# A change to a kernel

A Trainium2 kernel in raw Bass. Each change is traced through the code before it is run; then its result is given, and at the end why.

## The inputs

From the reference program:

~~~python
D_MODEL = 1024
BATCH = 1
SEQ = 1024
DEPTH = 1
DEC_BATCH = 1
DEC_SEQ = 512
PAST_LEN = 128
D_FF = 2816
N_HEADS_A = 8
N_KV_A = 2
HEAD_DIM_A = 64
GROUP_A = N_HEADS_A // N_KV_A
WINDOW = 128
BLOCK = 128
N_HEADS_B = 8
Q_LORA = 256
KV_LORA = 128
NOPE_B = 64
ROPE_B = 32
QK_DIM_B = NOPE_B + ROPE_B
V_DIM_B = 64
ROPE_THETA = 10000.0
EPS = 1e-6
A_Q = N_HEADS_A * HEAD_DIM_A
A_KV = N_KV_A * HEAD_DIM_A
IN_WIDTH = A_Q + 2 * A_KV + Q_LORA + KV_LORA + ROPE_B
MIX_WIDTH = N_HEADS_A * HEAD_DIM_A + N_HEADS_B * V_DIM_B
N_MOD = 9
kernel_name = "hymba_swa_mla_macaron_adaln_encoder"
_drawn_inputs = setup_inputs
def setup_inputs(seed: int = 0) -> dict:
    key = jax.random.key(seed)
    ks = jax.random.split(key, 32)
    f32 = jnp.float32
    def nrm(k, shape, std):
        return jax.random.normal(k, shape, f32) * std
    def gain(k, dim):
        return 1.0 + 0.02 * jax.random.normal(k, (DEPTH, dim), f32)
    L = DEPTH
    return {
        "x_prompt": nrm(ks[0], (BATCH, SEQ, D_MODEL), 1.0),
        "x_sample": nrm(ks[1], (DEC_BATCH, DEC_SEQ, D_MODEL), 1.0),
        "c_prompt": nrm(ks[2], (BATCH, D_MODEL), 1.0),
        "c_sample": nrm(ks[3], (DEC_BATCH, D_MODEL), 1.0),
        "ada_w": nrm(ks[4], (L, D_MODEL, N_MOD * D_MODEL), D_MODEL ** -0.5),
        "ada_b": nrm(ks[5], (L, N_MOD * D_MODEL), 0.02),
        "ffn1_norm": gain(ks[6], D_MODEL),
        "ffn1_wg": nrm(ks[7], (L, D_MODEL, D_FF), D_MODEL ** -0.5),
        "ffn1_wu": nrm(ks[8], (L, D_MODEL, D_FF), D_MODEL ** -0.5),
        "ffn1_wd": nrm(ks[9], (L, D_FF, D_MODEL), D_FF ** -0.5),
        "mix_norm": gain(ks[10], D_MODEL),
        "w_in": nrm(ks[11], (L, D_MODEL, IN_WIDTH), D_MODEL ** -0.5),
        "swa_q_norm": gain(ks[12], HEAD_DIM_A),
        "swa_k_norm": gain(ks[13], HEAD_DIM_A),
        "swa_sink": nrm(ks[14], (L, N_HEADS_A), 0.5),
        "mla_q_lora_norm": gain(ks[15], Q_LORA),
        "mla_w_uq": nrm(ks[16], (L, Q_LORA, N_HEADS_B * QK_DIM_B), Q_LORA ** -0.5),
        "mla_kv_lora_norm": gain(ks[17], KV_LORA),
        "mla_w_ukv": nrm(ks[18], (L, KV_LORA, N_HEADS_B * (NOPE_B + V_DIM_B)), KV_LORA ** -0.5),
        "mla_q_norm": gain(ks[19], QK_DIM_B),
        "mla_k_norm": gain(ks[20], QK_DIM_B),
        "w_out": nrm(ks[21], (L, MIX_WIDTH, D_MODEL), MIX_WIDTH ** -0.5),
        "ffn2_norm": gain(ks[22], D_MODEL),
        "ffn2_wg": nrm(ks[23], (L, D_MODEL, D_FF), D_MODEL ** -0.5),
        "ffn2_wu": nrm(ks[24], (L, D_MODEL, D_FF), D_MODEL ** -0.5),
        "ffn2_wd": nrm(ks[25], (L, D_FF, D_MODEL), D_FF ** -0.5),
        "final_norm": gain(ks[26], D_MODEL),
    }
def setup_inputs(seed=0):
    import zlib
    import numpy as np
    out = dict(_drawn_inputs(seed))
    spreads = {}
    factors = {'ffn1_norm': 6.682,
     'mix_norm': 8.0,
     'swa_q_norm': 8.0,
     'swa_k_norm': 8.0,
     'swa_sink': 8.0,
     'mla_q_lora_norm': 8.0,
     'mla_kv_lora_norm': 8.0,
     'mla_q_norm': 8.0,
     'mla_k_norm': 8.0,
     'ffn2_norm': 7.522,
     'final_norm': 2.823}
    for name, (base, spread) in spreads.items():
        noise = np.random.default_rng([zlib.crc32(name.encode()), seed]).standard_normal(out[name].shape)
        drawn = base * np.exp(spread * noise) if base else spread * noise
        out[name] = __import__('jax').numpy.asarray(drawn.astype(out[name].dtype))
    for name, factor in factors.items():
        out[name] = (out[name] * factor).astype(out[name].dtype)
    return out
~~~

## The kernel

This version passes the check below. Parts that the changes do not touch are left out, as marked.

~~~python
from contextlib import ExitStack
import concourse.bass as bass
import numpy as np
from concourse import mybir
F32 = mybir.dt.float32
F32R = mybir.dt.float32r
BF16 = mybir.dt.bfloat16
ALU = mybir.AluOpType
ACT = mybir.ActivationFunctionType
AX_X = mybir.AxisListType.X
P = 128
D = 1024
# ... lines 13 to 16 left out
NCH = TOK // CH
# ... lines 18 to 49 left out
def build(nc, io):
    with ExitStack() as ctx:
# ... lines 52 to 152 left out
        z_sb, z_sq, sw_hl, qb_sb, kb_sb = placed(HW + 37888, [
            ("z_sb", [P, W_IN], F32), ("z_sq", [P, 5 * P], F32), ("sw_hl", [P, 2, 5 * P], F32R),
            ("qb_sb", [P, HB, QKB], F32), ("kb_sb", [P, HB, QKB], F32)])
# ... lines 156 to 168 left out
        x_sqm, = placed(HW + 37888, [("x_sqm", [P, 2, 2, TOK], F32)])
# ... lines 170 to 215 left out
        sq_used = sem("sq_used")
        sq_paired = sem("sq_paired")
        root_ready = sem("root_ready")
# ... lines 219 to 279 left out
        ones_set = sem("ones_set")
        va_written, sw_written, vb_written = sem("va_written"), sem("sw_written"), sem("vb_written")
# ... lines 282 to 303 left out
        def first_round(f, it):
            return f == 0 and isinstance(it, int) and it == 0
        def gu_order(f, it):
            if first_round(f, it):
                return [(n, c) for c in range(NCH) for n in range(2)] + [(n, c) for n in (2, 3) for c in range(NCH)]
            if f == 1 and isinstance(it, int) and it == 0:
# ... lines 310 to 329 left out
        def last_round(it):
            return isinstance(it, int) and it == NPAIR - 1
# ... lines 332 to 340 left out
        def ffn_loads(sp, f):
# ... lines 342 to 344 left out
            def body(it, ada):
                for n in range(UNITS):
# ... lines 347 to 354 left out
                    if n == 1 and f == 0 and isinstance(it, int) and it == 0:
# ... lines 356 to 387 left out
        def ffn_split_lo(pool, f):
            base = f * PER_FFN
            def body(it, ada):
                for n in range(UNITS):
                    pool.wait_ge(w_hi_ready, it * UNITS + (base + n + 1))
                    pool.tensor_tensor(W_lo[:, n % WS, :], raw[:, n % RS, :], W_hi[:, n % WS, :].bitcast(F32),
                                       ALU.subtract).then_inc(w_ready, 1)
            ffn_rounds(pool, f, body)
        def three_pass(pe, out, w_hi, w_lo, m_hi, m_lo, first, last):
            pe.matmul(out, w_hi, m_hi, start=first, stop=False)
            pe.matmul(out, w_hi, m_lo, start=False, stop=False)
            return pe.matmul(out, w_lo, m_hi, start=False, stop=last)
        def ada_reduce(pe, it):
            pe.wait_ge(acc_done, it * (NCH * KD) + DS)
            pe.wait_ge(ada_chain, ada_unit(it, ADA_PER - 1) * ADA_N + 3 * ADA_N)
            for j in range(P // QB):
                mm = pe.matmul(PS[j * QB:(j + 1) * QB, 6, 0:2 * ADA_PER], fold[:, :],
                               ada_part[:, :, :, j].rearrange("p r s -> p (r s)"), start=True, stop=True)
            mm.then_inc(ada_red, 1)
        def first_pairs(pe):
            for n in range(2):
                pe.wait_ge(w_ready, n + 1 + RS)
            for c in range(NCH):
                col = slice(c * CH, (c + 1) * CH)
                pe.wait_ge(silu_done, c + 1)
                pe.wait_ge(hid_ready, c + 1)
                if c == 1:
                    pe.wait_ge(ada_kept, 6)
                for k in range(KD):
                    pe.wait_ge(h_ready, (c + 1) * KD + k + 1)
                    w = slice(k * P, (k + 1) * P)
                    for n in range(2):
                        mm = three_pass(pe, PS[:, 3 * n + c, :], W_hi[:, n, w], W_lo[:, n, w],
                                        H_hi[:, k, col], H_lo[:, k, col], k == 0, k == KD - 1)
                        if k == KD - 1:
                            mm.then_inc(ffn_steps, 1)
            ada_turn(pe, 4)
            ada_turn(pe, 5)
        def ffn_pe(pe, f):
            def body(it, ada):
                if first_round(f, it):
                    first_pairs(pe)
                for n, c in gu_order(f, it):
                    if first_round(f, it) and n < 2:
                        continue
                    t, role = n // 2, n % 2
                    pe.wait_ge(w_ready, it * UNITS + (f * PER_FFN + n + 1 + RS))
                    if n == 0:
                        pe.wait_ge(h_ready, (f * NCH + c + 2) * KD)
                    pe.wait_ge((silu_done, hid_ready)[role], it * 6 + (f * FT * NCH + t * NCH + c + 1))
                    for k in range(KD):
                        col = slice(c * CH, (c + 1) * CH)
                        w = slice(k * P, (k + 1) * P)
                        mm = three_pass(pe, PS[:, 3 * role + c, :], W_hi[:, n % WS, w], W_lo[:, n % WS, w],
                                        H_hi[:, k, col], H_lo[:, k, col], k == 0, k == KD - 1)
                    mm.then_inc(ffn_steps, 1)
                    if ada and n * NCH + c == ADA_AT:
                        ada_reduce(pe, it)
                    if f == 1 and isinstance(it, int) and it == 0 and (n, c) == (0, 0):
                        sums_pe(pe, 2, NCH - 1, 1)
                for t in range(2):
                    pe.wait_ge(w_ready, it * UNITS + (f * PER_FFN + 5 + t + RS))
                if ada:
                    pe.wait_ge(ada_mod_kept, it)
                for c in range(NCH):
                    pe.wait_ge(hid_ready, it * 6 + (f * FT * NCH + NCH + c + 1 + 3))
                    for m in range(KD):
                        i = c * KD + m
                        pe.wait_ge(acc_done, it * (NCH * KD) + (f * NPAIR * NCH * KD + i + 1))
                        for t in range(2):
                            w = slice(m * P, (m + 1) * P)
                            col = slice(c * CH, (c + 1) * CH)
                            mm = three_pass(pe, PS[:, 6 + i % DS, :], W_hi[:, 1 + t, w], W_lo[:, 1 + t, w],
                                            hid_hi[:, t, col], hid_lo[:, t, col], t == 0, t == 1)
                        mm.then_inc(ffn_steps, 1)
                        if f == 0 and last_round(it) and c > 0 and m in (3, 6):
# ... lines 464 to 471 stand in the diff
            ffn_rounds(pe, f, body)
        def hid_silu(act, f, it, t, c):
            act.wait_ge(ffn_steps, gu_step(f, it, 2 * t, c))
            act.activation(hid_g[:, t, c * CH:(c + 1) * CH], PS[:, c, :], ACT.Silu).then_inc(silu_done, 1)
        def hid_high(act, f, it, t, c):
            i = t * NCH + c
            act.wait_ge(prod_done, it * 6 + (f * FT * NCH + i + 1 + 3))
            if i == 0:
                act.wait_ge(ffn_steps, pair_start(f, it))
            act.activation(hid_hi[:, t, c * CH:(c + 1) * CH], PS[:, 3 + c, :], ACT.Copy).then_inc(hid_hi_done, 1)
        def ffn_act(act, f):
            def body(it, ada):
                for n in range(4):
                    if n == 3 and not first_round(f, it) or not isinstance(it, int) or it > 0:
                        ffn_split_hi(act, f, it, n)
                for t in range(2):
                    for c in range(NCH + 1):
                        if c < NCH:
                            hid_silu(act, f, it, t, c)
                        if first_round(f, it) and t == 0 and c == 2:
                            ffn_split_hi(act, 0, 0, 3)
                        if c > 0:
                            hid_high(act, f, it, t, c - 1)
                    if t == 0:
                        ffn_split_hi(act, f, it, 4)
                        ffn_split_hi(act, f, it, 5)
                if f == 0 and last_round(it):
                    mix_weight_hi(act, range(4))
                    sums_act(act, 1, 0)
                    mix_weight_hi(act, range(4, N_MW))
                    root_act(act, 1, 0)
                    sums_act(act, 1, 1)
                    act.wait_ge(gate_ready, 2)
                    act_h(act, 0)
# ... lines 506 to 512 stand in the diff
            out = PS[:, 6, 0:2 * ADA_PER].rearrange("p (j s) -> p j s", s=2)
            for c in range(NCH):
                mm = dve.tensor_tensor(mod[:, bass.ds(it * ADA_PER + (ADA_FIRST - ADA_PER), ADA_PER), c],
                                       out[:, :, int(c * CH >= S_PROMPT)],
                                       par[:, bass.ds(it * ADA_PER + (ADA_FIRST - ADA_PER), ADA_PER)], ALU.add)
            mm.then_inc(ada_mod_kept, 1)
        def ffn_dve(dve, f):
            g = 2 * f
            def body(it, ada):
                for t in range(2):
                    for r in range(3 * t, 3 * t + 3) if ada else ():
                        ada_sum(dve, it, r)
                    for c in range(NCH):
                        i = t * NCH + c
                        dve.wait_ge(silu_done, it * 6 + (f * FT * NCH + i + 1 + 3))
                        dve.wait_ge(ffn_steps, gu_step(f, it, 2 * t + 1, c))
                        col = slice(c * CH, (c + 1) * CH)
                        dve.tensor_tensor(PS[:, 3 + c, :], hid_g[:, t, col], PS[:, 3 + c, :], ALU.mult).then_inc(prod_done, 1)
                        dve.wait_ge(hid_hi_done, it * 6 + (f * FT * NCH + i + 1))
                        dve.tensor_tensor(hid_lo[:, t, col], PS[:, 3 + c, :], hid_hi[:, t, col].bitcast(F32),
                                          ALU.subtract).then_inc(hid_ready, 1)
                        if ada and i == NCH + 1:
                            ada_mods(dve, it)
                        if first_round(f, it) and i == NCH - 1:
                            first_gates(dve)
                if f == 0 and last_round(it):
                    later_mods(dve)
                for i in range(NCH * KD):
                    c, m = i // KD, i % KD
                    dve.wait_ge(ffn_steps, down_step(f, it, i))
                    xt = XT[:, m, c * CH:(c + 1) * CH]
                    dve.scalar_tensor_tensor(out=xt, in0=PS[:, 6 + i % DS, :], scalar=hgate[:, g, m, c:c + 1], in1=xt,
                                             op0=ALU.mult, op1=ALU.add).then_inc(acc_done, 1)
                    if f == 1 and last_round(it) and c > 0 and m % 2 == 0 and i > KD:
                        y_scale(dve, (c - 1) * TPC + m // 2 - 1 if m > 0 else (c - 1) * TPC - 1)
                    if f == 0 and last_round(it):
                        if i in (KD + 1, KD + 3):
                            pair_up(dve, 1, 0, (i - KD) // 2)
                        if i in (KD + 7, 2 * KD + 1):
                            root_dve(dve, 1, 0, int(i > 2 * KD))
                        if i in (2 * KD + 2, 2 * KD + 5):
                            pair_up(dve, 1, 1, (i - 2 * KD) // 4)
                if f == 1 and last_round(it):
                    for t in range((NCH - 1) * TPC - 1, NT):
                        y_scale(dve, t)
# ... lines 558 to 564 stand in the diff
            for b in (1, 2):
                for c in range(NCH):
                    sc, g = (SC1, SC2, SC3)[b] * KD, (G1, G2, G3)[b] * KD
                    dve.scalar_tensor_tensor(out=hscale[:, b, :, c], in0=mod[:, sc:sc + KD, c], scalar=1.0,
                                             in1=par[:, ROW_G + b * KD:ROW_G + (b + 1) * KD],
                                             op0=ALU.add, op1=ALU.mult)
                    mm = dve.tensor_scalar(hgate[:, b, :, c], mod[:, g:g + KD, c], (0.5, 1.0, 0.5)[b], None, ALU.mult)
            mm.then_inc(gate_ready, 1)
            dve.wait_ge(gate_ready, 2)
        NPP = KD // 2
        def sq_slot(i, j):
            if i // NCH == 1:
                c = i % NCH
                if c == 0 and j >= 4:
                    return x_sqw[j % 4 // 2][:, j % 2, :]
                if c == 2 and j == 7:
                    return x_sqa[:, :]
                return x_sqm[:, j % 4 // 2, j % 2, j // 4 * CH:(j // 4 + 1) * CH]
            return x_sq[:, j % 4, :]
        def rstd_of(i):
            c = i % NCH
            return rstd_m[:, c * CH:(c + 1) * CH] if i // NCH == 1 else rstd[:, c, :]
        def sums_act(act, b, c, span=(0, KD)):
            i, col = b * NCH + c, slice(c * CH, (c + 1) * CH)
            for j in range(*span):
                k = (j + 4) % KD if b == 0 else j
                if b == 0 and j == 4:
                    act.wait_ge(x_kept_v, 2 + TPC * (c + 1))
                if b == 2:
                    act.wait_ge(wo_added, c * KD + k + 1)
                if b == 1:
                    whole = c == 0 or c == 1 and j >= 4
                    act.wait_ge(acc_done, DS + (NPAIR - 1) * NCH * KD + c * KD + (KD if whole else j + 1))
                    if c > 0:
                        act.wait_ge(sq_used, (i - 1) * NPP + j // 2 + 3)
                else:
                    act.wait_ge(sq_used, i * NPP + j // 2 + 1)
                act.activation(sq_slot(i, j), XT[:, k, col], ACT.Square).then_inc(sq_ready, 1)
        def pair_up(eng, b, c, half=None):
            i = b * NCH + c
            for p in range(NPP) if half is None else range(2 * half, 2 * half + 2):
                eng.wait_ge(sq_ready, i * KD + 2 * p + 2)
                eng.tensor_tensor(sq_slot(i, 2 * p), sq_slot(i, 2 * p), sq_slot(i, 2 * p + 1), ALU.add).then_inc(sq_paired, 1)
        def root_act(act, b, c):
            i = b * NCH + c
            act.wait_ge(sq_used, i * NPP + (NPP + 2))
            act.activation(rstd_of(i), PS[:, (6, 5, 6)[b], :], ACT.Sqrt, bias=eps_col[:, 0:1],
                           scale=1.0 / D).then_inc(root_ready, 1)
        def sums_pe(pe, b, c, half=None):
            i = b * NCH + c
            pe.wait_ge(root_ready, i + 1)
            for p in range(NPP) if half is None else range(2 * half, 2 * half + 2):
                pe.wait_ge(sq_paired, i * NPP + p + 1)
                pe.matmul(PS[:, (6, 5, 6)[b], :], ones[:, :], sq_slot(i, 2 * p), start=(p == 0),
                          stop=(p == NPP - 1)).then_inc(sq_used, 1)
        def root_dve(dve, b, c, half=None):
            i = b * NCH + c
            dve.wait_ge(root_ready, i + 2)
            r = rstd_of(i) if half is None else rstd_of(i)[:, half * (CH // 2):(half + 1) * (CH // 2)]
            mm = dve.reciprocal(r, r)
            if half != 0:
                mm.then_inc(rstd_ready, 1)
        def apply_act(act, f, c, k):
            i, col = c, slice(c * CH, (c + 1) * CH)
            act.wait_ge(xn_ready, (NCH + i) * KD + (k + 1))
            act.activation(H_hi[:, k, col], xn2[:, k % 2, :], ACT.Identity,
                           bias=mod[:, (SH1, SH3)[f] * KD + k, c:c + 1]).then_inc(hi_ready, 1)
        def apply_act_first(act, c):
            col = slice(c * CH, (c + 1) * CH)
            for k in range(KD):
                act.wait_ge(xn_ready, c * KD + k + 1)
                act.activation(H_hi[:, k, col], xn[:, k % 2, :], ACT.Identity,
                               bias=mod[:, SH1 * KD + k, c:c + 1]).then_inc(hi_ready, 1)
        def apply_dve_first(dve, c):
            col = slice(c * CH, (c + 1) * CH)
            dve.wait_ge(rstd_ready, c + 1)
            for k in range(KD + 1):
# ... lines 642 to 738 left out
        def ada_turn(pe, b):
            pe.wait_ge(ada_kept, b + 1)
            if b >= 4:
                pe.wait_ge(root_ready, NCH + 1)
# ... lines 743 to 772 left out
        def x_sums(act, c):
# ... lines 774 to 784 left out
            act.activation(x_stat[:, c * TPC:(c + 1) * TPC, 1], x_stat[:, c * TPC:(c + 1) * TPC, 0], ACT.Sqrt,
                           bias=eps_col[:, 0:1], scale=1.0 / D).then_inc(root_ready, 1)
# ... lines 787 to 809 left out
        def start_act(act):
            act.sem_inc(x_kept_s, 2)
            act.sem_inc(silu_done, 3)
            act.sem_inc(root_ready, 1)
# ... lines 814 to 849 left out
        def spread_dve(dve, c):
            dve.wait_ge(root_ready, c + 2)
# ... lines 852 to 859 left out
            dve.sem_inc(x_kept_v, 2)
            dve.sem_inc(ada_chain, 2 * ADA_N - 1)
            dve.sem_inc(prod_done, 3)
            dve.sem_inc(h_ready, KD)
            dve.sem_inc(hid_ready, 3)
            dve.sem_inc(acc_done, 2)
            dve.memset(ones[:, :], 1.0)
            for i, n in enumerate((1, DA, QKB)):
                dve.memset(eps_col[:, i:i + 1], EPS * n)
            dve.memset(rows[:, :], 1.0).then_inc(consts_set, 1)
            dve.wait_ge(silu_ready, 1)
            dve.tensor_copy(par[:, :], PS[:, 4, 0:NROW]).then_inc(par_ready, 1)
            dve.tensor_tensor(fold4[:, :], ident[0:4, 0:2], ident[0:4, 2:4], ALU.add).then_inc(par_ready, 1)
            dve.wait_ge(silu_ready, 2)
            dve.tensor_tensor(c_hl[:, :, 2:4], silu_c[:, :, :], c_hl[:, :, 0:2].bitcast(F32), ALU.subtract).then_inc(par_ready, 1)
            x_keep_dve(dve, 0)
            spread_dve(dve, 0)
            x_keep_dve(dve, 1)
            spread_dve(dve, 1)
            x_keep_dve(dve, 2)
            spread_dve(dve, 2)
            for b in range(4):
                for p in range(KD // 2):
                    ada_split_lo(dve, b, p)
            dve.wait_ge(par_ready, 1)
            dve.wait_ge(ada_turned, 4)
            out = PS[:, 5, 0:2 * ADA_FIRST].rearrange("p (j s) -> p j s", s=2)
            for c in range(NCH):
                mm = dve.tensor_tensor(mod[:, 0:2 * KD, c], out[:, 0:2 * KD, int(c * CH >= S_PROMPT)], par[:, 0:2 * KD], ALU.add)
            mm.then_inc(mod_copied, 1)
            dve.wait_ge(mod_copied, 1)
            for c in range(NCH):
                mm = dve.scalar_tensor_tensor(out=hscale[:, 0, :, c], in0=mod[:, SC1 * KD:(SC1 + 1) * KD, c], scalar=1.0,
                                              in1=par[:, ROW_G:ROW_G + KD], op0=ALU.add, op1=ALU.mult)
            mm.then_inc(mod_ready, 1)
            dve.wait_ge(mod_ready, 1)
            dve.wait_ge(sq_used, 2 + NT)
            apply_dve_first(dve, 0)
            apply_dve_first(dve, 1)
            dve.wait_ge(ada_used, used_by(5))
            apply_dve_first(dve, 2)
        def first_gates(dve):
            dve.wait_ge(ada_turned, 6)
            out = PS[:, 6, 0:2 * ADA_FIRST].rearrange("p (j s) -> p j s", s=2)
            for c in range(NCH):
                mm = dve.tensor_tensor(mod[:, 2 * KD:3 * KD, c], out[:, 2 * KD:3 * KD, int(c * CH >= S_PROMPT)],
                                       par[:, 2 * KD:3 * KD], ALU.add)
            mm.then_inc(mod_copied, 1)
            dve.wait_ge(mod_copied, 2)
            mm = dve.tensor_scalar(hgate[:, 0, :, :], mod[:, G1 * KD:(G1 + 1) * KD, :], 0.5, None, ALU.mult)
            mm.then_inc(gate_ready, 1)
            dve.wait_ge(gate_ready, 1)
            dve.tensor_reduce(fold[:, :], ident[:, :].rearrange("p (j c) -> p c j", c=QB), AX_X, ALU.add).then_inc(ada_chain, 1)
        def mix_weight_loads(sp):
            sp.wait_ge(ffn_steps, gu_step(0, NPAIR - 1, 3, NCH - 1))
            for i, (src, raw_, _, _) in enumerate(mix_pieces):
                sp.dma_start(raw_, src).then_inc(mw_landed[i // 2], 16)
        def mix_weight_hi(act, pieces):
            for i in pieces:
                act.wait_ge(mw_landed[i // 2], 32)
                act.activation(mix_pieces[i][2], mix_pieces[i][1], ACT.Copy).then_inc(mw_hi_ready, 1)
        def mix_weight_lo(pool):
            for i, (_, raw_, hi, lo) in enumerate(mix_pieces):
                pool.wait_ge(mw_hi_ready, i + 1)
                pool.tensor_tensor(lo, raw_, hi.bitcast(F32), ALU.subtract).then_inc(mw_ready, 1)
        def tok(u):
            return bass.ds(u * P, P)
        def chunk_of(u):
            return bass.ds(u // TPC, 1)
        Z_PARTS = ((0, 3), (3, 6), (6, KD))
        def pe_z(pe, u, part):
            if part == 0:
                pe.wait_ge(gN.sem, gN.at(u, "h_lo"))
                pe.wait_ge(aZ.sem, aZ.at(u - 1, "z_copied"))
            for k in range(*Z_PARTS[part]):
                for b, (n0, n1) in enumerate(Z_COLS):
                    mm = three_pass(pe, PS[:, b, 0:n1 - n0], ht_hi[:, k, :], ht_lo[:, k, :],
# ... lines 937 to 944 stand in the diff
            for j in range(3):
                c0 = 768 + j * P
                mm = pe.transpose(PS[:, 3, j * P:(j + 1) * P], z_sb[:, c0:c0 + P], ident[:, :])
            mm.then_inc(*pL.tick("latent_T"))
        def pe_t_q(pe, u):
            pe.wait_ge(vM.sem, vM.at(u, "k_rope"))
            pe.wait_ge(aM.sem, aM.at(u, "k_root"))
            for h in range(HB):
                mm = pe.transpose(PS[0:QKB, turn_banks(u)[0] + h // 4, (h % 4) * P:(h % 4 + 1) * P], qb_sb[:, h, :], ident[:, :])
            mm.then_inc(*pT_.tick("qT"))
        def pe_t_k(pe, u):
            for h in range(HB):
                mm = pe.transpose(PS[0:QKB, turn_banks(u)[1] + h // 4, (h % 4) * P:(h % 4 + 1) * P], kb_sb[:, h, :], ident[:, :])
            mm.then_inc(*pT_.tick("kT"))
# ... lines 959 to 965 stand in the diff
                mm = pe.transpose(PS[:, 4 + j // 4, (j % 4) * P:(j % 4 + 1) * P], z_sq[:, j * P:(j + 1) * P],
                                  ident[:, :])
            mm.then_inc(*pS.tick("swT"))
        def pe_m(pe, u):
            pe.wait_ge(vL.sem, vL.at(u, "cT_lo"))
            qb, kvb = up_banks(u)
            if qb == 6:
                pe.wait_ge(vT.sem, vT.at(u - 1, "k_lo"))
            for b in range(2):
                for k in range(2):
                    mm = three_pass(pe, PS[:, qb + b, 0:384], cT_hi[:, k, :], cT_lo[:, k, :],
                                    uq_hi[:, k, b * 384:(b + 1) * 384], uq_lo[:, k, b * 384:(b + 1) * 384],
                                    k == 0, k == 1)
            mm.then_inc(*pM.tick("q"))
            if kvb == 4:
                pe.wait_ge(vS.sem, vS.at(u, "sw_lo"))
            for b in range(2):
                mm = three_pass(pe, PS[:, kvb + b, :], cT_hi[:, 2, :], cT_lo[:, 2, :],
                                ukv_hi[:, b * 512:(b + 1) * 512], ukv_lo[:, b * 512:(b + 1) * 512], True, True)
            mm.then_inc(*pM.tick("kv"))
        def act_h(act, u):
            act.wait_ge(gN.sem, gN.at(u, "x"))
            for k in range(KD):
                i = act.activation(hn[:, k, :], hn[:, k, :], ACT.Identity, bias=mod[:, SH2 * KD + k, chunk_of(u)],
                                   scale=hscale[:, 1, k, chunk_of(u)])
            i.then_inc(*aN.tick("h"))
        def act_h_hi(act, u):
            act.wait_ge(aN.sem, aN.at(u, "h"))
            act.wait_ge(pZ.sem, pZ.at(u - 1, "z"))
            act.activation(ht_hi[:, :, :], hn[:, :, :], ACT.Copy).then_inc(*aN.tick("h_hi"))
        def act_z1(act, u):
            act.wait_ge(pZ.sem, pZ.at(u, "z"))
            act.wait_ge(vZ.sem, vZ.at(u - 1, "qk"))
            act.wait_ge(gZ.sem, gZ.at(u - 1, "kr2"))
            act.wait_ge(pL.sem, pL.at(u - 1, "latent_T"))
            act.wait_ge(va_written, (u - 1) * 16 + 32)
            for b, (n0, n1) in enumerate(Z_COLS):
                i = act.activation(z_sb[:, n0:n1], PS[:, b, 0:n1 - n0], ACT.Copy)
            i.then_inc(*aZ.tick("z_copied"))
        def act_z2(act, u):
            act.wait_ge(aZ.sem, aZ.at(u, "z_copied"))
            act.wait_ge(pS.sem, pS.at(u - 1, "swT"))
            act.activation(z_sq[:, 0:256], z_sb[:, 768:1024], ACT.Square, accum_out=st[:, 10:11])
            act.activation(z_sq[:, 256:384], z_sb[:, 1024:1152], ACT.Square, accum_out=st[:, 11:12])
            act.activation(z_sq[:, 384:416], z_sb[:, 1152:1184], ACT.Square, accum_out=krs[:, bass.ds(u, 1)]) \
               .then_inc(*aZ.tick("c_squares"))
            act.wait_ge(aZ.sem, aZ.at(u, "c_squares"))
            act.activation(st[:, 10:11], st[:, 10:11], ACT.Sqrt, bias=eps_col[:, 0:1], scale=1.0 / QL)
            act.activation(st[:, 11:12], st[:, 11:12], ACT.Sqrt, bias=eps_col[:, 0:1], scale=1.0 / KVL) \
               .then_inc(*aZ.tick("c_root"))
        def act_z_squares(act, u):
            act.wait_ge(aZ.sem, aZ.at(u, "c_squares"))
            act.activation(z_sq[:, 0:640], z_sb[:, 0:640], ACT.Square).then_inc(*aZ.tick("squares"))
        def act_z_roots(act, u):
            act.wait_ge(vZ.sem, vZ.at(u, "sums"))
            act.activation(st[:, 0:8], st[:, 0:8], ACT.Sqrt, bias=eps_col[:, 1:2])
            act.activation(st[:, 8:10], st[:, 8:10], ACT.Sqrt, bias=eps_col[:, 0:1], scale=1.0 / DA) \
               .then_inc(*aZ.tick("qk_root"))
        def act_l(act, u):
            act.wait_ge(pL.sem, pL.at(u, "latent_T"))
            act.wait_ge(pM.sem, pM.at(u - 1, "kv"))
            for j in range(3):
                r = (ROW_QL, ROW_QL + 1, ROW_KVL)[j]
                i = act.activation(cT_hi[:, j, :], PS[:, 3, j * P:(j + 1) * P], ACT.Copy, scale=par[:, r:r + 1])
            i.then_inc(*aL.tick("cT_hi"))
        def act_m(act, u):
            act.wait_ge(pM.sem, pM.at(u, "q"))
            act.wait_ge(pT_.sem, pT_.at(u - 1, "kT"))
            q2 = qb_sb[:, :, :].rearrange("p (b h) d -> p b (h d)", b=2)
            s2_ = m_sq[:, :, :].rearrange("p (b h) d -> p b (h d)", b=2)
            qb, kvb = up_banks(u)
            act.activation(q2, PS[:, qb:qb + 2, 0:384], ACT.Copy)
            act.activation(s2_, PS[:, qb:qb + 2, 0:384], ACT.Square).then_inc(*aM.tick("q_copied"))
            act.wait_ge(pM.sem, pM.at(u, "kv"))
            act.wait_ge(vb_written, (u - 1) * 16 + 32)
            kv = PS[:, up_banks(u)[1]:up_banks(u)[1] + 2, :].rearrange("p b (h c) -> p (b h) c", c=NOPE + VB)
# ... lines 1042 to 1062 left out
        def act_t(act, u):
            act_t_q(act, u)
            act_t_k(act, u)
        def act_s(act, u):
# ... lines 1067 to 1107 left out
        def dve_s(dve, u):
# ... lines 1109 to 1159 left out
        def dve_t(dve, u):
# ... lines 1161 to 1167 left out
        def pool_x(pool, u):
            static = isinstance(u, int)
# ... lines 1170 to 1175 left out
        def pool_ones(pool, u):
            if isinstance(u, int) and u == 1:
                pool.wait_ge(xt_kept, 16)
                pool.memset(vb_out[:, :, VB:VB + 2], 1.0).then_inc(ones_set, 1)
        def pool_n(pool, u):
            if isinstance(u, int) and u == 0:
# ... lines 1182 to 1228 left out
              .then_inc(vb_written, 16)
        def sp_t(sp, u):
            for st_, scr, lo, written in ((qT_st, scr_qb, "q_lo", mq_written), (kT_st, scr_kb, "k_lo", mk_written)):
                sp.wait_ge(vT.sem, vT.at(u, lo))
                for i in range(2):
                    sp.dma_start(scr[i, :, :, tok(u)], st_[:, i, :, :].bitcast(F32)).then_inc(written, 16)
        def keep(sp, t0, t1):
            sp.dma_start(scr_xt[:, :, t0 * P:t1 * P], XT[:, :, t0 * P:t1 * P]).then_inc(xt_kept, 16)
        def sp_keep(sp, u):
            if isinstance(u, int) and u < 2:
                sp.wait_ge(xt_kept, 16 * (u + 1))
                keep(sp, TPC * (u + 1), TPC * (u + 2))
        def sp_swa(sp, u):
            if isinstance(u, int) and u == NT - 1:
                swa_loads(sp)
        def sp_swa_q(sp, u):
            if isinstance(u, int) and u == NT - 1:
                swa_tiles(sp, 1)
        def turns(eng, plan, done=(), last=None):
            lags = [lag for _, lag in plan]
            lo, hi = max(lags), NT + (min(lags) if last is None else min(lags + [0]))
            for u in range(min(lags), lo):
                for stage, lag in plan:
                    if 0 <= u - lag < NT and (stage, u - lag) not in done:
                        stage(eng, u - lag)
            with eng.Fori(lo, hi) as u:
                for stage, lag in plan:
                    stage(eng, u - lag)
            for u in range(hi, NT + max(lags) if last is None else NT):
                for stage, lag in plan:
                    if 0 <= u - lag < NT and (stage, u - lag) not in done:
                        stage(eng, u - lag)
            if last is not None:
                last(eng, NT - 2, NT - 1)
        def up_banks(u):
            return (0, 2) if isinstance(u, int) and u == NT - 1 else (6, 4)
        def turn_banks(u):
            return (0, 4) if isinstance(u, int) and u == NT - 1 else (4, 6)
        def seam_pe(pe, b, c):
            pe_latent(pe, c)
            pe_m(pe, c)
            pe_t(pe, b)
            pe_s(pe, c)
        def seam_act(act, b, c):
            act_m(act, b)
            act_l(act, c)
            act_z_squares(act, c)
            act_m_roots(act, b)
            act_z_roots(act, c)
            act_k_root(act, b)
            act_t(act, b)
            act_m(act, c)
            act_s(act, c)
            act_m_roots(act, c)
            act_k_root(act, c)
            act_kb(act, 0)
            act_t_q(act, c)
            act_max_row(act, units[0])
            act_t_k(act, c)
            act_sink(act, units[0])
        def seam_dve(dve, b, c):
            dve_z(dve, c)
            dve_m(dve, b)
            dve_l(dve, c)
            dve_z_sums(dve, c)
            dve_m_norm(dve, b)
            dve_k(dve, b)
            dve_z_qk(dve, c)
            dve_t(dve, b)
            dve_s(dve, c)
            dve_m(dve, c)
            dve_m_norm(dve, c)
            dve_k(dve, c)
        def mix_pe(pe):
            pe.wait_ge(mw_ready, N_MW)
            turns(pe, [(lambda e, u: pe_z(e, u, 0), 0), (pe_latent, 1), (lambda e, u: pe_z(e, u, 1), 0), (pe_t, 2),
                       (lambda e, u: pe_z(e, u, 2), 0), (pe_s, 1), (pe_m, 1)], last=seam_pe)
# ... lines 1306 to 1315 stand in the diff
        def mix_dma(sp):
            sp.wait_ge(w_ready, PER_FFN + RS)
            gain = {"a": (DA, ("swa_q_norm", "swa_k_norm"), gw_a, 0), "b": (ROPE, ("mla_q_norm", "mla_k_norm"), gw_b, NOPE)}
            for d, names, dst, c0 in gain.values():
                for s, name in enumerate(names):
                    g, hd = io[name][0, :], d // 2
                    sp.dma_start(dst[:, s, 0, :], g[c0:c0 + d].partition_broadcast(P)).then_inc(gains_landed, 16)
                    sp.dma_start(dst[:, s, 1, 0:hd], g[c0 + hd:c0 + d].partition_broadcast(P)).then_inc(gains_landed, 16)
                    sp.dma_start(dst[:, s, 1, hd:d], g[c0:c0 + hd].partition_broadcast(P)).then_inc(gains_landed, 16)
            sp.wait_ge(acc_done, DS + NPAIR * NCH * KD)
            keep(sp, 0, 2)
            turns(sp, [(sp_rope, 0), (sp_ropeb, 1), (sp_m, 2), (sp_swa, 1), (sp_t, 2), (sp_swa_q, 1), (sp_s, 1), (sp_z, 0), (sp_keep, 0)],
                  ((sp_t, NT - 1),))
        VW = DA + 2
        SWA_PARTS = ((0, 4), (4, NT - 1), (NT - 1, NT))
        def swa_part(key):
            return sum(1 for t0, _ in SWA_PARTS if t0 <= key) - 1
        class Unit:
            def __init__(self, u, kind, tile0, keys, head=0, group=0, part=0, seq=0):
                self.u, self.kind, self.tile0, self.keys = u, kind, tile0, keys
                self.head, self.group, self.part, self.seq = head, group, part, seq
                self.nk = len(keys)
                self.slot, self.m_slot = u % QR, u % MR
                self.rd = u % 2
                self.swa = kind == "swa"
                self.e = head % 2
                self.pieces = 2 if self.swa else 4
                self.q, self.q_sem = (q_swa, q_swa_landed) if self.swa else (q_ring, q_landed)
        units = []
        seqs = ((0, S_PROMPT // P), (S_PROMPT // P, S_SAMPLE // P))
        for first, n in seqs:
            for tile in range(first, first + n):
                for g in range(KVA):
                    keys = [k for k in (tile - 1, tile, tile + 1) if first <= k < first + n]
                    units.append(Unit(len(units), "swa", tile, keys, group=g))
        N_SWA = len(units)
        for seq, (first, n) in enumerate(seqs):
            for head in range(HB):
                for part in range(n // TPC):
                    units.append(Unit(len(units), "mla", first + part * TPC, list(range(n)), head=head, part=part, seq=seq))
        NU = len(units)
        steps = [(un, t) for un in units for t in range(un.nk)]
        first_step, maxes_before = {}, {}
        for un in units:
            first_step[un.u] = sum(v.nk for v in units[:un.u])
            maxes_before[un.u] = sum(v.pieces for v in units[:un.u])
        last_step = {un.u: first_step[un.u] + un.nk - 1 for un in units}
        turns_out = [un for un in units if un.swa or un.e == 1]
        turn_no = {un.u: i for i, un in enumerate(turns_out)}
        def done_at(u):
            return last_step[u] + 2 * PV_LAG
        N_ALL = len(steps) + 11
        def turns_until(u):
            return sum(1 for un in turns_out if un.u <= u)
        def k_slot(seq, head):
            return head % 2 if seq == 0 else 2 + head % 4
        def k_cols(seq, head):
            n = (S_PROMPT, S_SAMPLE)[seq]
            return (head % (2, 4)[seq]) * n
        def k_count(seq, head):
            return 32 * (head // (2, 4)[seq] + 1)
        def q_count(u):
            return sum(48 if v.swa else 16 for v in units[:u + 1] if v.slot == u % QR and v.swa == units[u].swa)
        def v_job(un):
            return un.seq * (HB // 2) + un.head // 2
        def max_bank(un, piece):
            return 4 + 2 * piece if un.u == 0 else 0
        def maxes_at(i):
            if i >= len(steps) or steps[i][0].u + 2 >= NU:
                return []
            (un, t), ahead = steps[i], units[steps[i][0].u + 2]
            return [(ahead, piece) for piece in range(ahead.pieces)
                    if t == (piece + 3 if un.nk == 8 else min(piece, un.nk - 1))]
        def pe_max(pe, un, piece):
            a = maxes_before[un.u] + piece
            if a >= 2:
                pe.wait_ge(reds_done, a - int(a == 2))
# ... lines 1393 to 1446 left out
        def pe_values(pe, un, t):
# ... lines 1448 to 1457 left out
            first, last = t == 0, t == un.nk - 1
# ... lines 1459 to 1464 left out
            pe.matmul(PS[0:VW, 4, :], v_hi, p_lo(i), start=False, stop=last).then_inc(pv_done, 1)
# ... lines 1466 to 1472 left out
        def o_cols(un):
            if un.swa:
                return CH + (un.u % 2) * 2 * P
            return (un.part if un.seq == 0 else (un.head // 2) % 2) * CH
# ... lines 1477 to 1522 left out
        def act_kb(act, part):
            t0, t1 = SWA_PARTS[part]
            act.wait_ge(swa_landed[part], 16 * 6)
# ... lines 1526 to 1633 left out
        def attention_dve(dve):
            dve.wait_ge(att_set, 3)
            dve.wait_ge(att_consts, 32)
            for un in units[0:2]:
                for piece in range(un.pieces):
                    dve_max(dve, un, piece)
                if un.u == 0:
                    dve_t(dve, NT - 1)
# ... lines 1642 to 1686 left out
        def swa_tiles(sp, part):
            t0, t1 = SWA_PARTS[part]
            for g in range(KVA):
# ... lines 1690 to 1692 left out
                sp.dma_start(swa_ka[0:DA, t0:t1, g, :].bitcast(F32), hi).then_inc(swa_landed[part], 16)
                sp.dma_start(swa_ka[DA:P, t0:t1, g, :].bitcast(F32), lo).then_inc(swa_landed[part], 16)
                sp.dma_start(swa_raw(t0, t1, g), scr_va[t0:t1, :, g * DA:(g + 1) * DA].rearrange("t p c -> p t c")) \
                  .then_inc(swa_landed[part], 16)
# ... lines 1697 to 1720 left out
        def attention_loads(sp):
# ... lines 1722 to 1724 left out
            def unit_of(seq, head, part):
                return next(un for un in units if not un.swa and (un.seq, un.head, un.part) == (seq, head, part))
# ... lines 1727 to 1747 left out
            for un in units:
# ... lines 1749 to 1766 left out
                if not un.swa and un.seq == 0 and un.part == 1:
# ... lines 1768 to 1774 left out
                if not un.swa and un.seq == 0 and un.part == 0 and un.e == 0 and un.head >= 2:
# ... lines 1776 to 1807 left out
        def wo_act(act):
            for i in range(NCH * KD):
# ... lines 1810 to 1817 left out
                if m == 5 and c >= 1:
                    root_act(act, 2, c - 1)
# ... lines 1820 to 1832 left out
            root_act(act, 2, NCH - 1)
# ... lines 1834 to 1842 left out
        def wo_pe(pe):
            pe.wait_ge(o_lo_done, len(turns_out))
            pe.wait_ge(exps_done, len(steps))
            for i in range(NCH * KD):
# ... lines 1847 to 1855 left out
                if m == 6:
                    sums_pe(pe, 2, c, 0)
                if c > 0 and m == 2:
                    sums_pe(pe, 2, c - 1, 1)
        def wo_dve(dve):
            for i in range(NCH * KD):
                c, m = i // KD, i % KD
                if c > 0 and m == 4:
                    root_dve(dve, 2, c - 1)
# ... lines 1865 to 1878 left out
            root_dve(dve, 2, NCH - 1)
# ... lines 1880 to 2010 left out
~~~

## The check

Each version is built for the chip and then run in the instruction-level simulator with its race detector on. The run must end, and the outputs must be finite and agree with the reference within bounds. A version can fail by a data race, a semaphore race, a deadlock, NaN or inf, wrong values, a read of memory that it has not written, or a refusal by the build. The simulator fills memory that was never written with NaN and refuses most reads of bytes that still belong to an earlier tile.

## Change 1, to the kernel above

~~~diff
--- before.py
+++ after.py
@@ -464,8 +464,6 @@
                             sums_pe(pe, 1, c - 1, m // 6)
                         if f == 1 and last_round(it) and c > 0 and m % 2 == 1:
                             y_turn(pe, (c - 1) * TPC + m // 2)
-                if f == 0 and last_round(it):
-                    sums_pe(pe, 1, NCH - 1, 0)
                 if f == 1 and last_round(it):
                     for j in range(TPC):
                         y_turn(pe, (NCH - 1) * TPC + j)
@@ -506,7 +504,6 @@
                     act_h_hi(act, 0)
                     root_act(act, 1, 1)
                     sums_act(act, 1, 2)
-                    root_act(act, 1, 2)
             ffn_rounds(act, f, body)
         def ada_mods(dve, it):
             dve.wait_ge(ada_red, it)
@@ -558,7 +555,6 @@
                 if f == 0 and last_round(it):
                     pair_up(dve, 1, 2)
                     root_dve(dve, 1, 1)
-                    root_dve(dve, 1, 2)
             ffn_rounds(dve, f, body)
         def later_mods(dve):
             dve.wait_ge(ada_mod_kept, ADA_ITS)
@@ -937,8 +933,8 @@
                                     win_hi[:, k, n0:n1], win_lo[:, k, n0:n1], k == 0, k == KD - 1)
             if part == 2:
                 mm.then_inc(*pZ.tick("z"))
-            if part == 0 and isinstance(u, int) and u == 0:
-                sums_pe(pe, 1, NCH - 1, 1)
+            if part == 2 and isinstance(u, int) and u == 0:
+                sums_pe(pe, 1, NCH - 1)
         def pe_latent(pe, u):
             pe.wait_ge(vZ.sem, vZ.at(u, "ckv"))
             pe.wait_ge(vL.sem, vL.at(u - 1, "cT_lo"))
@@ -959,7 +955,15 @@
         def pe_t(pe, u):
             pe_t_q(pe, u)
             pe_t_k(pe, u)
+        def act_last_root(act, u):
+            if isinstance(u, int) and u == 0:
+                root_act(act, 1, NCH - 1)
+        def dve_last_root(dve, u):
+            if isinstance(u, int) and u == 0:
+                root_dve(dve, 1, NCH - 1)
         def pe_s(pe, u):
+            if isinstance(u, int) and u == 0:
+                pe.wait_ge(root_ready, 2 * NCH + 1)
             pe.wait_ge(vZ.sem, vZ.at(u, "qk"))
             pe.wait_ge(vT.sem, vT.at(u - 1, "q_lo"))
             for j in range(5):
@@ -1306,10 +1310,10 @@
         def mix_act(act):
             act.wait_ge(gate_ready, 2)
             turns(act, [(act_m, 2), (act_z_squares, 1), (act_m_roots, 2), (act_z_roots, 1), (act_l, 1), (act_k_root, 2),
-                        (act_h, -1), (act_t, 2), (act_h_hi, -1), (act_s, 1), (act_z1, 0), (act_z2, 0)], ((act_h, 0), (act_h_hi, 0)), seam_act)
+                        (act_h, -1), (act_t, 2), (act_h_hi, -1), (act_s, 1), (act_z1, 0), (act_z2, 0), (act_last_root, 0)], ((act_h, 0), (act_h_hi, 0)), seam_act)
         def mix_dve(dve):
             turns(dve, [(dve_z, 1), (dve_m, 2), (dve_z_sums, 1), (dve_m_norm, 2), (dve_k, 2), (dve_z_qk, 1), (dve_l, 1),
-                        (dve_t, 2), (dve_s, 1)], last=seam_dve)
+                        (dve_t, 2), (dve_s, 1), (dve_last_root, 1)], last=seam_dve)
         def mix_pool(pool):
             pool.wait_ge(gains_landed, 16 * 12)
             turns(pool, [(pool_m, 2), (pool_x, -1), (pool_z, 1), (pool_ones, 0), (pool_n, -1)])
~~~

### Trace

Step 1, the diff in order.
- `ffn_pe`: removes `sums_pe(pe, 1, NCH - 1, 0)`, pairs 0 and 1 of chunk 2, at the end of FFN 0. It touches bank 5 and `sq_used`.
- `ffn_act`: removes `root_act(act, 1, 2)`, which reads bank 5, writes `rstd_m` and increments `root_ready`.
- `ffn_dve`: removes `root_dve(dve, 1, 2)`, which works on `rstd_m` and `rstd_ready`.
- `pe_z`: removes the half-1 sums after part 0 of unit 0 and adds `sums_pe(pe, 1, NCH - 1)`, all four pairs, after part 2.
- New `act_last_root` and `dve_last_root`, active for static u = 0 only. `pe_s(0)` gains `wait_ge(root_ready, 2 * NCH + 1)`.
- `mix_act` gets `(act_last_root, 0)` last in its plan; `mix_dve` gets `(dve_last_root, 1)` last.

Step 2, sizes. TOK covers 1024 + 512 = 1536 tokens, so with P = 128 NT = 12. `SWA_PARTS` and `XT` slicing agree with NCH = 3, CH = 512, TPC = 4. KD = 8, so NPP = 4. For b = 1, c = 2, i = 5.

Step 3, do the semaphore counts still add up? For `sq_used`, the wait `dve.wait_ge(sq_used, 2 + NT)` puts the count at 14 after the first norm. Chunks 0 and 1 of the mix norm bring it to 18 and 22, chunk 2 to 26. `root_act(1, 2)` waits for 5*4 + 6 = 26. The last `sums_act(1, 2)` wait is 4*4 + 3 + 3 = 22, which chunk 1 supplies during the FFN. For `root_ready`: 1 at start, 4 after the three `x_sums`, 5 and 6 after mix chunks 0 and 1, 7 after the moved root. `sums_pe` waits for i + 1 = 6, `root_dve` for i + 2 = 7, and `pe_s(0)` for 2*3 + 1 = 7. All values are reached, and the later `wo` counts keep their base.

Step 4, is each new stage emitted exactly once? In `mix_act` the lags run from -1 to 2, so static trips are u = -1, 0, 1 and the loop starts at 2. `act_last_root` with lag 0 meets u = 0 in trip 0; trip 1 passes 1, and the loop passes a symbolic value. In `mix_dve` the lags are 1 and 2, so only trip 1 is static, and it passes `dve_last_root` u = 0. The tail passes integers near 11. Both act once.

Step 5, can they deadlock? ACT in trip 0 runs `act_h(1)`, `act_h_hi(1)`, `act_z1(0)`, `act_z2(0)`, then the root, which waits for PE. PE in trip 0 runs `pe_z(0)` parts 0 to 2 and then the sums, which need `sq_paired` = 24 from `pair_up(dve, 1, 2)`. That call still stands in `ffn_dve` and needs only `sums_act(1, 2)`, still in `ffn_act`. The DVE root follows `dve_s(0)`, which depends on `pe_s(0)`, which needs `root_ready` 7 from ACT trip 0. No cycle appears. The lines of `pool_n` that may wait for `rstd_ready` are left out. The old code made PE pass `gN.at(0, "h_lo")` before it finished the chunk-2 sums, so the production of that value cannot have needed the third root; waits for later units are not visible.

Step 6, PSUM. Is bank 5 free until the root has read it? `pe_z` writes one bank per `Z_COLS` entry, starting at 0, and `act_z1(0)` reads those. `pe_latent(0)` writes bank 3. `pe_s(0)` writes bank 4 for j = 0 to 3 and bank 5 for j = 4, and its new wait for `root_ready` 7 puts it after the ACT read. `pe_m(0)` follows `pe_s(0)` on PE and takes banks 6, 7 and 4, 5. In trip 1 the part-1 z matmuls use the z banks. That closes bank 5 through the added wait.

Step 7, SBUF. What do the moved matmuls read, and who takes those bytes next? The declarations are

`z_sb, z_sq, sw_hl, qb_sb, kb_sb = placed(HW + 37888, ...)` and `x_sqm, = placed(HW + 37888, [("x_sqm", [P, 2, 2, TOK], F32)])`.

Both begin at the same address. W_IN is 512 + 256 + 256 + 128 + 32 = 1184, so, relative to that base:
- `z_sb` is bytes 0 to 4736 per partition.
- `z_sq` is 4736 to 7296.
- `sw_hl` is 7296 to 12416.
- `qb_sb` is 12416 to 15488.

`sq_slot(5, 2p)` gives `x_sqm[:, j % 4 // 2, j % 2, j // 4 * CH : ...]` with a row of 6144 bytes:
- p = 0, j = 0: bytes 0 to 2048.
- p = 1, j = 2: 12288 to 14336.
- p = 2, j = 4: 2048 to 4096.
- p = 3, j = 6: 14336 to 16384.

So pairs 0 and 2 lie wholly inside `z_sb`.

Step 8, is the first write of `z_sb` ordered after those reads? In `pe_z`, part 2 of unit 0 issues `mm.then_inc(*pZ.tick("z"))` and only afterwards `sums_pe(pe, 1, NCH - 1)`. `act_z1(0)` waits for `pZ.at(0, "z")`; its other waits, `vZ`, `gZ`, `pL` and `va_written`, name unit -1 and say nothing about this PE work. Then `act.activation(z_sb[:, n0:n1], ...)` writes bytes 0 to 4736.

Formerly the sums preceded the z tick in PE order. The Trainium skill's TensorE page says matmuls complete in program order, so the tick covered them. Now the tick's matmul comes before the sums in PE order, so the tick does not cover them. `sq_used` would show their end, but ACT waits for it only in `act_last_root`, after `act_z1(0)` and `act_z2(0)`.

Step 9, could another edge on ACT close this? Before `act_z1(0)` ACT runs `act_h(1)`, waiting on `gN` "x" of unit 1, and `act_h_hi(1)`, waiting on `aN` and `pZ` "z" of unit 0. Those take time, perhaps more than four matmuls need, but none depends on the sums. `sums_pe` waits for `root_ready` and `sq_paired`, neither produced after `act_z1`. The ACT write and PE reads are therefore unordered both ways: a write-after-read race on `x_sqm`/`z_sb`.

Step 10, remaining overlaps. The `z_sq` bytes miss all four pair slots. Pair 1 also touches the last 128 bytes of `sw_hl`, and pairs 1 and 3 touch `qb_sb`; visible uses of those come after `pe_s(0)` or `pe_m(0)`, which follow the sums on PE. No second fault is needed.

Step 11, weighing. Counts, emission and bank 5 hold. The unordered overwrite in step 8 exists on every schedule of the graph, even if timing spares the values. If ACT won, the sums would be wrong, but the race detector should report first. The forecast is a data race in SBUF between `act_z1(0)` and the chunk-2 `sums_pe`.

Verdict before the run: it fails with a data race (chance of passing: 4 in 100).

### Result

The version failed with a data race.

~~~text
RaceCondition: Single-core race (core 0)
WRITE(z_sb) without proper synchronization with prior op READ(x_sqm) which is PE instruction #5078, but this WRITE is only synchronized with PE instructions through #5077.
Prior Instruction I-3424 :  PE Matmult wait:S[sq_paired]>=21 out=[dt.float32@PS_set+2560:[[4096, 128], [1, 512]]] in=[dt.float32@x_sqm_set:[[6144, 128], [1, 512]], dt.float32@ones_set:[[128, 128], [1, 128]]] start_tensor_calc=True stop_tensor_calc=False tile_size=(128, 128) tile_position=(0, 0)  update:S[sq_used]++1
Current Instruction I-10454 : ACT Activation wait:S[va_written]>=16 out=[dt.float32@z_sb_set:[[1184, 128], [1, 512]]] in=[dt.float32@PS_set:[[4096, 128], [1, 512]], 0, 1, 0] func=ActivationFunctionType.Copy 
~~~

## Trying a fix

Steps 7 and 8 already found this fault. The message's PE READ of x_sqm waiting for sq_paired>=21 is pair 0 of chunk 2, and I-10454, the ACT Copy into z_sb, is the first copy of act_z1(0). The z tick reaches only PE #5077, one short of #5078.

~~~diff
--- before.py
+++ after.py
@@ -928,4 +928,6 @@
                 pe.wait_ge(gN.sem, gN.at(u, "h_lo"))
                 pe.wait_ge(aZ.sem, aZ.at(u - 1, "z_copied"))
+            if part == 2 and isinstance(u, int) and u == 0:
+                sums_pe(pe, 1, NCH - 1)
             for k in range(*Z_PARTS[part]):
                 for b, (n0, n1) in enumerate(Z_COLS):
@@ -934,6 +936,4 @@
             if part == 2:
                 mm.then_inc(*pZ.tick("z"))
-            if part == 2 and isinstance(u, int) and u == 0:
-                sums_pe(pe, 1, NCH - 1)
         def pe_latent(pe, u):
             pe.wait_ge(vZ.sem, vZ.at(u, "ckv"))
~~~

The four sums now stand before the last z matmuls, so the z tick again covers every read of x_sqm before act_z1(0) writes. They use bank 5 while the z groups use other banks, and sq_paired 24 needs nothing from z. No count moves. The risk lies in the late root: left-out pool_n lines may wait for the third rstd_ready of this norm, or read rstd_m without a sufficient wait, which the first race could have hidden. Chance of passing: 76 in 100.

The patched version passed the check.

The run confirms that with the sums before the part 2 matmuls of unit 0 the z tick covers their reads, and that the forecast's worry about left-out `pool_n` lines came to nothing in the simulator; the patched version was not run on a chip. It cures the fault. It gives up the change's place after part 2, so the z tick now waits for the sums. A wait in `act_z1(0)` for `sq_used` >= 26 could keep that place.

## Why change 1 failed

An engine may overwrite bytes that an earlier matmul reads only once a wait, its own or one in a chain that leads to it, has shown that matmul complete; the increment of that matmul or of a later one in its queue shows this. This follows from the overlapping placement and the race message. In the starting kernel both halves of these sums preceded the z tick in PE order, which protected them. The skill's big picture page says engines are independent and unsynchronised access to the same memory is a real hazard, so a chip could get wrong sums too (not run).

The trace in hindsight. The forecast was right, by the right cause. Step 8 decided it, resting on step 7's byte ranges, which recount correctly.

Step 4 is false for DVE: "The tail passes integers near 11". With lags 1 and 2 and `last` set, `hi` is 12 and `range(12, 12)` is empty; of these two plans only ACT's has a tail trip, 11. `seam_dve`, which gets 10 and 11, does not call `dve_last_root`, so the step's conclusion stands.

Step 5's `pool_n` remark and step 6's z banks rested on left-out lines. The patched version's pass settles both doubts for the simulator, since it keeps the late root and runs the bank 5 sums between the z matmuls. Step 10 named no second fault, but its list of overlaps is short by one: `kb_sb` begins at byte 15488, so pair 3 also covers its first 896 bytes.

To carry over. When a matmul that reads a buffer moves behind an increment, list the tensors placed on the same bytes and check that each first writer is held, before the write, by a wait that shows the moved matmul complete, directly or through another engine that has waited for it; a wait in a later stage of the writer's queue is too late.
